# A change to a kernel

A Trainium2 kernel in Tile. Each change is traced through the code before it is run; then its result is given, and at the end why.

## The inputs

From the reference program:

~~~python
D_MODEL = 1024
BATCH = 1
SEQ = 512
DEPTH = 1
CHUNK = 64
Q_BLOCK = 128
HEAD_DIM = 64
H_DIFF = 4
H_FOX = 6
H_CHUNK = 6
N_PREV_CHUNKS = 8
REL_CLIP = 128
D_FF = 2816
CONV_WIDTH = 3
PLE_DIM = 256
EPS = 1e-6
NEG_INF = -1e30
W_DIFF = H_DIFF * HEAD_DIM
W_FOX = H_FOX * HEAD_DIM
W_CHUNK = H_CHUNK * HEAD_DIM
MIX_WIDTH = W_DIFF + W_FOX + W_CHUNK
IN_SIZES = (W_DIFF,) * 5 + (W_FOX,) * 3 + (H_FOX,) + (W_CHUNK,) * 3
IN_COLS = sum(IN_SIZES)
IN_SPLITS = tuple(int(c) for c in np.cumsum(IN_SIZES)[:-1])
ALIBI_SLOPES = tuple(2.0 ** (-8.0 * (h + 1) / H_DIFF) for h in range(H_DIFF))
kernel_name = "hymba_style_chunk_causal_hybrid_block"
_drawn_inputs = setup_inputs
def setup_inputs(seed: int = 0) -> dict:
    key = jax.random.key(seed)
    ks = jax.random.split(key, 20)
    f32 = jnp.float32
    nrm = lambda k, shape, s: jax.random.normal(k, shape, f32) * s
    gain = lambda k, shape: 1.0 + 0.05 * jax.random.normal(k, shape, f32)
    return {
        "x": jax.random.normal(ks[0], (BATCH, SEQ, D_MODEL), f32),
        "p": jax.random.normal(ks[1], (DEPTH, BATCH, SEQ, PLE_DIM), f32),
        "ln_mix": gain(ks[2], (DEPTH, D_MODEL)),
        "w_in": nrm(ks[3], (DEPTH, D_MODEL, IN_COLS), D_MODEL ** -0.5),
        "qk_gain": gain(ks[4], (DEPTH, 6, HEAD_DIM)),
        "lam_params": nrm(ks[5], (DEPTH, 4, HEAD_DIM), 0.1),
        "subln_gain": gain(ks[6], (DEPTH, HEAD_DIM)),
        "fgate_bias": jax.random.uniform(ks[7], (DEPTH, H_FOX), f32, 1.0, 4.0),
        "rel_bias": nrm(ks[8], (DEPTH, H_CHUNK, 2 * REL_CLIP + 1), 0.1),
        "w_out": nrm(ks[9], (DEPTH, MIX_WIDTH, D_MODEL), MIX_WIDTH ** -0.5),
        "ln_ffn": gain(ks[10], (DEPTH, D_MODEL)),
        "w_up": nrm(ks[11], (DEPTH, D_MODEL, 2 * D_FF), D_MODEL ** -0.5),
        "conv_w": nrm(ks[12], (DEPTH, CONV_WIDTH, 2 * D_FF), CONV_WIDTH ** -0.5),
        "conv_b": nrm(ks[13], (DEPTH, 2 * D_FF), 0.02),
        "w_down": nrm(ks[14], (DEPTH, D_FF, D_MODEL), D_FF ** -0.5),
        "ln_ple": gain(ks[15], (DEPTH, D_MODEL)),
        "w_ple_gate": nrm(ks[16], (DEPTH, D_MODEL, D_MODEL), D_MODEL ** -0.5),
        "w_ple_proj": nrm(ks[17], (DEPTH, PLE_DIM, D_MODEL), PLE_DIM ** -0.5),
    }
def setup_inputs(seed=0):
    import zlib
    import numpy as np
    out = dict(_drawn_inputs(seed))
    spreads = {}
    factors = {'subln_gain': 2.674, 'rel_bias': 8.0, 'conv_b': 4.475, 'ln_ple': 21.549}
    for name, (base, spread) in spreads.items():
        noise = np.random.default_rng([zlib.crc32(name.encode()), seed]).standard_normal(out[name].shape)
        drawn = base * np.exp(spread * noise) if base else spread * noise
        out[name] = __import__('jax').numpy.asarray(drawn.astype(out[name].dtype))
    for name, factor in factors.items():
        out[name] = (out[name] * factor).astype(out[name].dtype)
    return out
~~~

## The kernel

This version passes the check below. Parts that the changes do not touch are left out, as marked.

~~~python
from contextlib import ExitStack
import concourse.bass as bass
import concourse.tile as tile
from concourse import mybir
from concourse.masks import make_identity
from concourse._compat import with_exitstack
F32 = mybir.dt.float32
F32R = mybir.dt.float32r
BF16 = mybir.dt.bfloat16
AF = mybir.ActivationFunctionType
ALU = mybir.AluOpType
AX = mybir.AxisListType
P = 128
D = 1024
S = 512
NT = S // P
KD = D // P
HD = 64
FF = 2816
NF = FF // P
PLE = 256
EPS = 1e-6
NEG = -1e30
CLIP = 128
NREL = 2 * CLIP + 1
LAM0 = 0.2
SLOPES = [2.0 ** (-8.0 * (h + 1) / 4) for h in range(4)]
IN_COLS = 3590
C_MIX, C_QK, C_SUB, C_CONV0, C_CONV1, C_PLE, C_CONV2, C_CONVB, C_FGB, C_LAM, NSMALL = (
    0, 8, 14, 16, 60, 104, 112, 156, 200, 206, 462)
PARTS = []
# ... lines 32 to 38 left out
FG_COLS = 2432
@with_exitstack
def kernel_body(ctx: ExitStack, tc: tile.TileContext, x, xt, pt_in, small, g_ffn_in, bias_c,
                             w_in, w_out, w_up, w_down, w_ple_gate, w_ple_proj, out):
    nc = tc.nc
    def f32(ap):
        return ap.bitcast(F32)
    cp = ctx.enter_context(tc.tile_pool(name="cp", bufs=1))
    dp = ctx.enter_context(tc.tile_pool(name="dp", bufs=1, space=bass.MemoryType.DRAM))
    ps = ctx.enter_context(tc.tile_pool(name="ps", bufs=1, space=bass.MemoryType.PSUM))
    class Engine:
        def __init__(self, eng):
            self.eng, self.pinned, self.last = eng, False, None
        def __getattr__(self, op):
            def do(*a, **k):
                ins = getattr(self.eng, op)(*a, **k)
                if self.pinned:
                    tc.keep_in_program_order(ins)
                    self.last = ins.ins
                return ins
            return do
    pe, act, dve = Engine(nc.tensor), Engine(nc.scalar), Engine(nc.vector)
    def bank(tag, name):
        return ps.tile([P, 512], F32, tag=tag, bufs={"z": 2, "s": 2, "t": 3, "o": 1}[tag], name=name)
    h = cp.tile([P, NT, D], F32, tag="h", name="h")
    Th = [cp.tile([P, 4, S], F32R, tag=f"Th{g}", name=f"Th{g}") for g in range(2)]
    Tl = [cp.tile([P, 4, S], F32R, tag=f"Tl{g}", name=f"Tl{g}") for g in range(2)]
    ident = cp.tile([P, P], F32, tag="ident", name="ident")
    make_identity(nc, ident)
    nhalf = cp.tile([P, 8], F32, tag="nhalf", name="nhalf")
    dve.memset(nhalf, -0.5)
    onec = cp.tile([P, 1], F32, tag="onec", name="onec")
    dve.memset(onec, 1.0)
    rstd = cp.tile([P, NT, 4], F32, tag="rstd", name="rstd")
    WARM = 6
    cols = cp.tile([P, 206], F32, tag="cols", name="cols")
    def col(c0, i=0):
        return cols[:, c0 + i : c0 + i + 1]
    pi = ctx.enter_context(tc.tile_pool(name="pi", bufs=1))
    W = {"pool": pi, "n": 768, "raw": 4, "hi": 8, "lo": 8}
    def load_w(src_fn, nk, m, n, name, eng=dve, gain=None, later=False):
        wp, we = W["pool"], W["n"]
        raw = wp.tile([P, we], F32, tag="wraw", bufs=W["raw"], name=f"{name}_r")
        for dst, src in src_fn(raw):
            dma = nc.sync.dma_start(out=dst, in_=src)
            if later:
                tc.keep_in_program_order(dma)
        hi = wp.tile([P, we], F32R, tag="whi", bufs=W["hi"], name=f"{name}_h")
        lo = wp.tile([P, we], F32R, tag="wlo", bufs=W["lo"], name=f"{name}_l")
        hv, lv = (t[:, : nk * n].rearrange("p (k c) -> p k c", k=nk) for t in (hi, lo))
        rv = raw[:, : nk * m].rearrange("p (k c) -> p k c", k=nk)
        if later:
            def split():
                act.copy(hv[:, :, :m], rv)
                eng.tensor_tensor(out=lv[:, :, :m], in0=rv, in1=f32(hv[:, :, :m]), op=ALU.subtract)
                return hv, lv
            return split
        if eng == "dma":
# ... lines 97 to 99 left out
            return hv, lv
        if gain is not None and eng is nc.gpsimd:
            for k in range(nk):
                eng.tensor_scalar(rv[:, k], rv[:, k], gain[:, k : k + 1], 1.0, ALU.mult, ALU.mult)
        if gain is None or eng is nc.gpsimd:
            act.copy(hv[:, :, :m], rv)
            eng.tensor_tensor(out=lv[:, :, :m], in0=rv, in1=f32(hv[:, :, :m]), op=ALU.subtract)
# ... lines 107 to 111 left out
        return hv, lv
    def load_rect(w, k0, nk, c0, ncol, name, eng=dve, gain=None):
        rows = w[k0 * P : (k0 + nk) * P, c0 : c0 + ncol].rearrange("(k p) c -> p k c", p=P)
        return load_w(lambda raw: [(raw[:, : nk * ncol].rearrange("p (k c) -> p k c", k=nk), rows)],
                      nk, ncol, ncol, name, eng, gain)
    def mm3(acc, ah, al, bh, bl, first, last, **k):
        pe.matmul(acc, ah, bh, start=first, stop=False, **k)
        pe.matmul(acc, ah, bl, start=False, stop=False, **k)
        pe.matmul(acc, al, bh, start=False, stop=last, **k)
    def token_stats(t, src, junk, last=False):
        r = rstd[:, t, :]
        ins = act.activation(junk, src, AF.Square, accum_out=r[:, 0:1])
        if last:
            tc.keep_in_program_order(ins)
        nc.gpsimd.tensor_scalar(r[:, 1:2], r[:, 0:1], 1.0 / D, EPS, ALU.mult, ALU.add)
        nc.gpsimd.tensor_tensor(out=r[:, 2:3], in0=r[:, 1:2], in1=nhalf[:, 0:1], op=ALU.pow)
        nc.gpsimd.tensor_scalar(r[:, 3:4], r[:, 2:3], r[:, 2:3], 1.0 / HD, ALU.mult, ALU.mult)
    def split_cols(src, t, g, name, gain=None, tag="t"):
        pt = bank(tag, f"{name}_t{t}_{g}")
        for k in range(4):
            pe.transpose(pt[:, k * P : (k + 1) * P], src[:, k * P : (k + 1) * P], ident)
        v = pt.rearrange("p (k c) -> p k c", k=4)
        dh = Th[g][:, :, t * P : (t + 1) * P]
        dl = Tl[g][:, :, t * P : (t + 1) * P]
        if gain is None:
            act.copy(dh, v)
            dve.tensor_tensor(out=dl, in0=v, in1=f32(dh), op=ALU.subtract)
            return
        gk = [gain[:, 4 * g + k : 4 * g + k + 1] for k in range(4)]
        for k in range(4):
            act.activation(dh[:, k], v[:, k], AF.Copy, scale=gk[k])
        for k in range(4):
            dve.scalar_tensor_tensor(dl[:, k], v[:, k], gk[k], f32(dh[:, k]), ALU.mult, ALU.subtract)
    def tcol(T, k, t):
        return T[k // 4][:, k % 4, t * P : (t + 1) * P]
    p1 = tc.tile_pool(name="p1", bufs=1, side="right")
    ap = p1.__enter__()
    oall = ap.tile([P, 6, S], F32, tag="oall", name="oall")
    def in_w(j, engs=None):
        n = w_in[j].shape[3]
        name = f"{PARTS[j][0]}{'b' if PARTS[j][1] else ''}"
        def load(kk, later):
            return load_w(lambda raw: [(raw[:, : 2 * n].rearrange("p (k c) -> p k c", k=2), w_in[j][kk])],
                          2, n, n, f"{name}_{kk}", engs[kk] if engs else dve, later=later)
        return [lambda later=False, kk=kk: load(kk, later) for kk in range(KD // 2)]
    XB = [oall[:, i, :] for i in range(3)]
    XB += [ap.tile([P, S], F32, tag=tag, bufs=n, name=f"xb{tag}{i}") for tag, n in (("bias", 3), ("fbias", 2)) for i in range(n)]
    WA = h[:, 1:, :].rearrange("p t c -> p (t c)").rearrange("p (k c) -> p k c", k=KD)
    def load_k(k, eng=nc.sync):
        tc.keep_in_program_order(nc.sync.dma_start(out=XB[k], in_=xt[k]))
        tc.keep_in_program_order(eng.dma_start(out=WA[:, k], in_=w_in[0][k // 2][:, k % 2, :]))
    def load_x(t):
        tc.keep_in_program_order(nc.sync.dma_start(out=h[:, t, :], in_=x[t * P : (t + 1) * P, :]))
# ... lines 165 to 174 left out
    def warm(n):
        for _ in range(n):
            pe.transpose(wm[:, 0:P], ident, ident)
    UP, DN = slice(0, HD), slice(HD, P)
    HALF = (UP, DN)
    KL = [[ap.tile([P, S], F32R, tag=f"kl{b}{i}", name=f"kl{b}{i}") for i in range(2)] for b in range(2)]
    KL_FREE = list(KL)
# ... lines 182 to 186 left out
    DONE = set()
    def done(*key):
        DONE.add(key)
    def need(*keys):
        for key in keys:
            assert key in DONE, key
    def stats(t):
        token_stats(t, h[:, t, :], ap.tile([P, D], BF16, tag="e3", bufs=2, name=f"n1_sq{t}"))
        done("n", t)
    warm(WARM)
    z0 = [bank("zzss"[t], f"A0_z{t}") for t in range(NT)]
    def first_products():
        for k in range(KD):
            n = 384
            if k % 2 == 0:
                wh, wl = (pi.tile([P, 768], F32R, tag=f"w{q}", bufs=W[q], name=f"A0_{k // 2}_{q}") for q in ("hi", "lo"))
# ... lines 203 to 230 left out
    fgb = ap.tile([P, 6], F32, tag="fgb", name="fgb")
    tc.keep_in_program_order(nc.gpsimd.dma_start(out=fgb, in_=small[:, C_FGB : C_FGB + 6]))
    lam_t = ap.tile([P, 4, HD], F32, tag="e1", bufs=2, name="lam_t")
    tc.keep_in_program_order(nc.gpsimd.dma_start(out=lam_t, in_=small[:, C_LAM : C_LAM + 256].rearrange("p (j c) -> p j c", j=4)))
    gq = cp.tile([P, 8], F32, tag="gq", name="gq")
# ... lines 236 to 245 left out
    X = {}
    def lam_init():
        lam_p = ap.tile([P, 2, HD], F32, tag="e0", bufs=2, name="lam_p")
        dve.tensor_tensor(out=lam_p[:, 0, :], in0=lam_t[:, 0, :], in1=lam_t[:, 1, :], op=ALU.mult)
        dve.tensor_tensor(out=lam_p[:, 1, :], in0=lam_t[:, 2, :], in1=lam_t[:, 3, :], op=ALU.mult)
        lam_s = ap.tile([P, 4], F32, tag="lams", name="lam_s")
        dve.tensor_reduce(out=lam_s[:, 0:2], in_=lam_p, axis=AX.X, op=ALU.add)
        act.activation(lam_s[:, 2:4], lam_s[:, 0:2], AF.Exp)
        nlam = ap.tile([P, 1], F32, tag="nlam", name="nlam")
        dve.tensor_tensor(out=nlam, in0=lam_s[:, 3:4], in1=lam_s[:, 2:3], op=ALU.subtract)
        nc.gpsimd.tensor_scalar(nlam, nlam, -LAM0, 1.0, ALU.add, ALU.mult)
        X["nlam"] = nlam
    fg = oall[:, 3, :].rearrange("p (t c) -> p t c", t=NT)
    dve.memset(fg, 0.0)
    def qk_sums(z, t, name):
        sq = ap.tile([P, 2 * P], F32, tag="sq", bufs=1, name=f"{name}_sq{t}")
        act.activation(sq, z[:, 0 : 2 * P], AF.Square)
        rs = ap.tile([P, 8], F32, tag="rs", bufs=3, name=f"{name}_rs{t}")
        dve.tensor_reduce(out=rs[:, 0:4], in_=sq.rearrange("p (g c) -> p g c", c=HD), axis=AX.X, op=ALU.add)
        nc.gpsimd.tensor_scalar(rs[:, 0:4], rs[:, 0:4], rstd[:, t, 3:4], EPS, ALU.mult, ALU.add)
        nc.gpsimd.tensor_tensor(out=rs[:, 4:8], in0=rs[:, 0:4], in1=nhalf[:, 0:4], op=ALU.pow)
        return rs
    def qk_scale(z, zn, t, rs):
        dve.scalar_tensor_tensor(zn[:, t, :].rearrange("p (g c) -> p g c", c=HD),
                                       z[:, 0 : 2 * P].rearrange("p (g c) -> p g c", c=HD), rstd[:, t, 2:3],
                                       rs[:, 4:8].unsqueeze(2).broadcast_to([P, 4, HD]), ALU.mult, ALU.mult)
    def feature_cols(zn, j, name):
        pt = bank("t", f"{name}_p")
        for t in range(NT):
            pe.transpose(pt[:, t * P : (t + 1) * P], zn[:, t, j * P : (j + 1) * P], ident)
        return pt
    def move(dst, src):
        nc.gpsimd.tensor_scalar(dst, f32(src), 1.0, 1.0, ALU.mult, ALU.mult)
    def split_q(zn, g, name):
        pt = feature_cols(zn, 0, name)
        q0, q1 = (ap.tile([P, S], F32R, tag="q", bufs=4, name=f"{name}_q{i}") for i in range(2))
        lo = ap.tile([P, S], F32R, tag="ql", bufs=1, name=f"{name}_ql")
        act.activation(q0, pt, AF.Identity, scale=g)
        dve.scalar_tensor_tensor(lo, pt, g, f32(q0), ALU.mult, ALU.subtract)
        move(q1[DN], q0[DN])
        move(q0[DN], lo[UP])
        move(q1[UP], lo[DN])
        return q0, q1
    def split_k(zn, g, name):
        pt = feature_cols(zn, 1, name)
        k0, k1 = (ap.tile([P, S], F32R, tag="k", bufs=4, name=f"{name}_k{i}") for i in range(2))
        kl = KL_FREE.pop(0)
        act.activation(k0, pt, AF.Identity, scale=g)
        for hh in range(2):
            c = HALF[hh]
            dve.scalar_tensor_tensor(kl[hh][c, :], pt[c, :], g[c, :], f32(k0[c, :]), ALU.mult, ALU.subtract)
        move(k1[DN], k0[DN])
        move(k1[UP], k0[DN])
        move(k0[DN], k0[UP])
        return (k0, k1), kl
    GAIN = {"A": 0, "B": 2, "C": 4}
    V, QK, ZN = {}, {}, {}
    def project(ws, n, t, z, evac, prefetch):
        for k in range(KD):
            wh, wl = ws[k // 2]
            mm3(z[:, :n], tcol(Th, k, t), tcol(Tl, k, t), wh[:, k % 2, :], wl[:, k % 2, :], k == 0, k == KD - 1)
            if k < KD - 1:
                yield
        evac()
        for w in prefetch:
            w()
        yield
    def in_unit(pr, part, n, t, ws, prefetch):
        name = f"{pr}{'b' if part else ''}"
        if t == 0:
            ZN[pr, part] = ap.tile([P, NT, 2 * P], F32, tag="zn", bufs=2, name=f"{name}_zn")
            if part == 0:
                V[pr] = ap.tile([P, NT, 2 * P], F32R, tag="V", bufs=3, name=f"{pr}_V")
# ... lines 319 to 322 left out
        def evac():
            if part == 0:
                v = V[pr]
                vh = bass.AP(v.tensor, v[:, t, :].offset, [v.ap[0], [192, 2], [1, HD]])
                zv = z[:, 2 * P : 3 * P].rearrange("p (g c) -> p g c", c=HD)
                act.activation(vh, zv, AF.Copy, scale=rstd[:, t, 2:3])
                dve.scalar_tensor_tensor(v[:, t, HD : HD + P].rearrange("p (g c) -> p g c", c=HD), zv,
                                               rstd[:, t, 2:3], f32(vh), ALU.mult, ALU.subtract)
            elif n > 2 * P:
                dve.scalar_tensor_tensor(fg[:, t, 0:6], z[:, 2 * P : 2 * P + 6], rstd[:, t, 2:3], fgb,
                                               ALU.mult, ALU.add)
            return qk_sums(z, t, name)
        def evac_done(rs=None):
            qk_scale(z, ZN[pr, part], t, rs or evac())
            done("in", pr, part, t)
# ... lines 338 to 340 left out
    def qk_cols(pr, part):
        need(*(("in", pr, part, t) for t in range(NT)))
        g = GAIN[pr[0]]
        zn = ZN[pr, part]
        q = split_q(zn, gq[:, g : g + 1], f"{pr}_q{part}")
        yield
        QK[pr, part] = (q, *split_k(zn, col(C_QK, g + 1), f"{pr}_k{part}"))
        yield
    fk_d = dp.tile([6, S], F32, tag="fk_d", name="fk_d")
    fq = ap.tile([P, NT, 8], F32, tag="fq", name="fq")
    def forget_cumsum():
        need(*(("in", "A0", 1, t) for t in range(NT)))
        xv = fg[:, :, 0:6]
        fa = ap.tile([P, NT, 6], F32, tag="fa", name="fa")
# ... lines 355 to 362 left out
        fs = ap.tile([P, S], F32, tag="bias", bufs=3, name="fs")
        ones = ap.tile([P, S], F32, tag="bias", bufs=3, name="f_ones")
        nc.gpsimd.memset(ones, 1.0)
        dve.tensor_tensor_scan(fs, ones, pf, 0.0, ALU.mult, ALU.add)
        nf = ap.tile([6, S], F32, tag="bias", bufs=3, name="nf")
# ... lines 368 to 376 left out
    ptc = [ap.tile([P, S], F32R, tag=f"ptc{b}", name=f"ptc{b}") for b in range(2)]
    for b in range(2):
        act.activation(ptc[b][:, 0:P], ident, AF.Copy, scale=0.0)
    def head_bias(kind, hd):
        tb = ap.tile([P, S], F32, tag="bias", bufs=3, name=f"bias_{kind}{hd}")
# ... lines 382 to 390 left out
        dg = ap.tile([P, S], F32, tag="fbias", bufs=2, name=f"dg_{hd}")
# ... lines 392 to 395 left out
    def softmax_map(m, hh, qb, bias, rowb, name):
        L = (qb + 1) * P
        N = max(L, 256)
# ... lines 399 to 403 left out
        e = ap.tile([P, L], F32, tag=f"e{qb}", bufs=2, name=f"{name}_e")
        st = ap.tile([P, 4], F32, tag="st", bufs=12, name=f"{name}_st")
# ... lines 406 to 418 left out
    BIAS, PROB, PT, O, PTC_OF = {}, {}, {}, {}, []
# ... lines 420 to 442 left out
    def prob_cols(pr, hh):
        probs = PROB[pr, hh]
        tiles = []
        for kb in range(2):
# ... lines 447 to 450 left out
            th = ap.tile([P, S], F32R, tag="pth", bufs=3, name=f"{pr}_{hh}_pth{kb}")
            tl = ap.tile([P, S], F32R, tag="ptl", bufs=3, name=f"{pr}_{hh}_ptl{kb}")
# ... lines 453 to 469 left out
    def values(pr, hh):
# ... lines 471 to 486 left out
        tmp = ap.tile([P, S], F32, tag="otmp", bufs=1, name=f"{pr}_{hh}_ot")
# ... lines 488 to 492 left out
    def kind_done(pr):
        return pr[0] != "A"
    def subln(pr):
        need(("o_raw", pr, 0), ("o_raw", pr, 1))
        o = O[pr]
        sq = ap.tile([P, S], F32, tag="otmp", bufs=1, name=f"{pr}_osq")
        act.activation(sq, o, AF.Square)
        pm = bank("o", f"{pr}_pm")
        pe.matmul(pm, bones, sq, start=True, stop=True)
        mt = ap.tile([P, S], F32, tag="fbias", bufs=2, name=f"{pr}_mt")
        dve.tensor_scalar(mt, pm, 1.0 / HD, EPS, ALU.mult, ALU.add)
        y = ap.tile([P, S], F32, tag="fbias", bufs=2, name=f"{pr}_y")
# ... lines 505 to 511 left out
        done("o", pr, 1)
        yield
    def split_o(k0, k1, c, eng=dve):
        need(*(("o", pairs[k], hh) for k in range(k0, k1) for hh in range(2)))
        if c.stop == S:
            for k in range(k0, k1):
                done("split", k)
        g, ks = k0 // 4, slice(k0 % 4, (k1 - 1) % 4 + 1)
        o = oall[:, k0 % 6 : (k1 - 1) % 6 + 1, c]
        act.copy(Th[g][:, ks, c], o)
        eng.tensor_tensor(out=Tl[g][:, ks, c], in0=o, in1=f32(Th[g][:, ks, c]), op=ALU.subtract)
    def out_unit(n, t, ks, wts, prefetch):
        acc = bank("s" if n and ks[0] else "z", f"wo_{ks[0]}_{n}_{t}")
        for k in ks:
            mm3(acc, tcol(Th, k, t), tcol(Tl, k, t), wts[k][0][:, 0], wts[k][1][:, 0], k == ks[0], k == ks[-1])
            if k != ks[-1]:
                yield
        hv = h[:, t, n * S : (n + 1) * S]
        dve.tensor_tensor(out=hv, in0=hv, in1=acc, op=ALU.add)
        for w in prefetch:
            w()
        yield
    pairs = ["A0", "A1", "B0", "B1", "B2", "C0", "C1", "C2"]
    steps = {}
    def at(slot, gen, *args, start=1, early=0):
        steps.setdefault(slot, []).append((start, early, gen, args))
    def step(early, g):
        if early:
            with tc.high_priority(offset=early):
                next(g)
        else:
            next(g)
    def run(fill, todo):
        todo = [(start, early, gen(*args)) for start, early, gen, args in todo]
        for j in range(8):
            next(fill, None)
            while todo and j >= todo[0][0]:
                try:
                    step(*todo[0][1:])
                    break
                except StopIteration:
                    todo.pop(0)
        for _ in fill:
            pass
        for _, early, g in todo:
            try:
                while True:
                    step(early, g)
            except StopIteration:
                pass
    T = {
        "A0a": (6, 1), "A0b": (9, 3),
        "fc": (10, 0), "A1a": (15, 2), "A1b": (17, 0), "A0s01": (10, 4), "A0s02": (10, 7),
        "A0p0": (12, 6), "A0s11": (12, 6), "A0v0": (13, 6), "A0s12": (13, 5), "A0p1": (16, 2), "A0v1": (16, 7),
        "A0n": (17, 2), "A1s01": (18, 1), "A1s02": (18, 5), "A1p0": (20, 5), "A1s11": (21, 0), "A1v0": (21, 7),
        "A1s12": (21, 5), "A1p1": (23, 1), "A1v1": (24, 5), "A1n": (27, 2), "B0a": (22, 0), "B0s0": (24, 0),
        "B0s1": (24, 1), "B0p0": (25, 0), "B0v0": (25, 1), "B0p1": (26, 0), "B0v1": (26, 7), "B1a": (24, 2),
        "B1s0": (25, 2), "B1s1": (26, 1), "B1p0": (27, 1), "B1v0": (28, 2), "B1p1": (28, 3), "B1v1": (29, 1),
        "B2a": (28, 4), "B2s0": (29, 5), "B2s1": (30, 4), "B2p0": (30, 7), "B2v0": (32, 1), "B2p1": (32, 1),
        "B2v1": (33, 3), "C0a": (32, 6), "C0s0": (33, 5), "C0s1": (34, 4), "C0p0": (34, 4), "C0v0": (35, 7),
        "C0p1": (36, 0), "C0v1": (36, 4), "C1a": (36, 3), "C1s0": (37, 5), "C1s1": (38, 4), "C1p0": (38, 6),
        "C1v0": (40, 0), "C1p1": (40, 0), "C1v1": (40, 6), "C2a": (40, 2), "C2s0": (41, 3), "C2s1": (42, 1),
        "C2p0": (42, 1), "C2v0": (43, 3), "C2p1": (43, 7), "C2v1": (44, 7), "wA0b": (0, 0), "wA1a": (2, 0),
        "wA1b": (2, 0), "wB0a": (2, 0), "wB1a": (2, 0), "wB2a": (2, 0), "wC0a": (2, 0), "wC1a": (2, 0),
        "wC2a": (2, 0), "wO0": (0, 0), "wO1": (0, 4), "wO6": (0, 4),
    }
    EARLY = {"C1s1": 40, "B1v0": 80, "C0s1": 40, "C2v0": 80, "C1p0": 80, "B2s0": 40, "B0p1": 10, "B0p0": 10, "A0b": 10, "C2v1": 40, "B1p1": 20, "C1s0": 80, "A1b": 10, "A0v1": 40, "C0v1": 10, "C2a": 20, "A1v1": 80, "C2p1": 20, "A1p0": 40, "B2v0": 40, "B0a": 10, "A0s12": 80, "B0v0": 40, "B1s1": 20, "A1s11": 80, "B1p0": 10, "A0s11": 40, "B0s1": 80, "C2p0": 20, "B0s0": 40, "C0p1": 40, "C2s1": 20, "A0s02": 80, "B2a": 20, "A0n": 40, "A1s12": 40, "C0v0": 20, "A0s01": 20, "B2s1": 10}
    def add(key, gen, *args):
        at(T[key][0], gen, *args, start=T[key][1], early=EARLY.get(key, 0))
    def lo_by(key, n):
        a, b = T["w" + key]
        return ([dve] * n + [nc.gpsimd] * min(b, n) + ["dma"] * min(a, n))[-n:]
    add("A0a", qk_cols, "A0", 0)
    add("A0b", qk_cols, "A0", 1)
    add("fc", forget_cumsum)
    add("A1a", qk_cols, "A1", 0)
    add("A1b", qk_cols, "A1", 1)
    for pr in ("A0", "A1"):
        add(pr + "s01", scores, pr, 0, (0, 1))
# ... lines 591 to 607 left out
    for k in steps:
        steps[k].sort(key=lambda x: x[0])
    pe.pinned = True
    wo = {}
    WO_BY = {(k, n): e for n in range(2) for k, e in enumerate(lo_by(f"O{n}", 6))}
    WO_BY.update(zip([(6, 0), (6, 1), (7, 0), (7, 1)], lo_by("O6", 4)))
    def wo_load(k, n):
        def load():
            wo[k, n] = load_rect(w_out, k, 1, n * S, S, f"wo{k}_{n}", WO_BY[k, n])
        return load
    slot = 0
    slot = 4
    act.pinned = dve.pinned = True
    ws_b = first_products()
    act.pinned = dve.pinned = False
    first_done = act.last, dve.last
    lam_init()
    def load_next(f, nxt, j):
        if j > 1:
            nxt.append(f())
            return
        with tc.issue_after(first_done[0]), tc.issue_after(first_done[1]):
            nxt.append(f())
    ws = ws_b
    for j, (pr, part, *_) in enumerate(PARTS[1:], 1):
        n = w_in[j].shape[3]
        nxt = []
        if j + 1 < len(PARTS):
            q = PARTS[j + 1]
            pre = [[lambda f=f, j=j: load_next(f, nxt, j)] for f in in_w(j + 1, lo_by(q[0] + "ab"[q[1]], 4))]
        else:
            pre = [[wo_load(k, 0) for k in ks] for ks in ((0, 1), (2, 3), (4,), (5,))]
# ... lines 640 to 663 left out
    def last_out(t):
        for n in range(2):
            for _ in out_unit(n, t, (6, 7), {k: wo[k, n] for k in (6, 7)}, []):
                pass
    p1.__exit__(None, None, None)
    mp = ctx.enter_context(tc.tile_pool(name="mp", bufs=1, side="right", reuse_waits="tile"))
    def mtmp(dt, m, name):
        return mp.tile([P, S * m], dt, tag="conv", bufs=8, name=name)
    pproj = mp.tile([P, NT, D], F32, tag="pproj", name="pproj")
    g_ffn = mp.tile([P, D], F32, tag="gain", name="g_ffn")
    nc.sync.dma_start(out=g_ffn, in_=g_ffn_in)
    HN = {}
    def ffn_norm(t):
        token_stats(t, h[:, t, :], mtmp(BF16, 2, f"n2_sq{t}"))
        HN[t] = []
        for g in range(2):
            c = slice(g * S, (g + 1) * S)
            hn = mtmp(F32, 1, f"n2_hn{t}_{g}")
            dve.scalar_tensor_tensor(hn, h[:, t, c], rstd[:, t, 2:3], g_ffn[:, c], ALU.mult, ALU.mult)
            HN[t].append(hn)
    def ffn_cols(t):
        for g in range(2):
            split_cols(HN[t][g], t, g, "n2")
    pT, WPP = [], {}
    def ple_cols():
        pin = mp.tile([P, 2, S], F32, tag="pin", bufs=2, name="pin")
        nc.sync.dma_start(out=pin, in_=pt_in.rearrange("k p c -> p k c"))
        for k in range(2):
            pt = pin[:, k]
            th = mp.tile([P, S], F32R, tag=f"pTh{k}", name=f"pTh{k}")
            tl = mp.tile([P, S], F32R, tag=f"pTl{k}", name=f"pTl{k}")
            act.copy(th, pt)
            dve.tensor_tensor(out=tl, in0=pt, in1=f32(th), op=ALU.subtract)
            pT.append((th, tl))
    def ple_load(n):
        WPP[n] = []
        hi = mp.tile([P, 2, S], F32R, tag="gain", name=f"wpp{n}_h")
        lo = mp.tile([P, 2, S], F32R, tag="gainrow", name=f"wpp{n}_l")
        for k in range(2):
            raw = pi.tile([P, 768], F32, tag="wraw", bufs=4, name=f"wpp{k}_{n}_r")[:, :S]
            nc.sync.dma_start(out=raw, in_=w_ple_proj[k * P : (k + 1) * P, n * S : (n + 1) * S])
            act.copy(hi[:, k], raw)
            nc.gpsimd.tensor_tensor(out=lo[:, k], in0=raw, in1=f32(hi[:, k]), op=ALU.subtract)
            WPP[n].append((hi[:, k : k + 1], lo[:, k : k + 1]))
    def ple_unit(n, t):
        acc = bank("zs"[t % 2], f"pp_{n}_{t}")
        for k in range(2):
            a, b = (o[:, t * P : (t + 1) * P] for o in pT[k])
            mm3(acc, a, b, WPP[n][k][0][:, 0], WPP[n][k][1][:, 0], k == 0, k == 1)
        act.copy(pproj[:, t, n * S : (n + 1) * S], acc)
    U, UW = {}, {}
    def load_up(f):
        eng = nc.gpsimd if f == 0 else dve
        def load(c0, nk, name, eng):
            return load_w(lambda raw: [(raw[:, : nk * P], w_up[f][:, c0 * P : (c0 + nk) * P])], nk, P, P, name, eng)
        w6 = [load(6 * g, 6, f"wu{c}", eng) for g, c in enumerate((f, NF + f))]
        w2 = load(12, 4, f"wu{f}_2", dve)
        for g, c in enumerate((f, NF + f)):
            UW[c] = [tuple(w[:, k] for w in w6[g]) for k in range(6)] + [tuple(w[:, 2 * g + k] for w in w2) for k in range(2)]
    def up_part(f, c):
        if f not in UW:
            load_up(f)
        if f not in U:
            U[f] = bank("z" if f < NF else "s", f"u{f}")
        for k in range(KD):
            hi, lo = UW[f][k]
            mm3(U[f][:, c], hi, lo, Th[k // 4][:, k % 4, c], Tl[k // 4][:, k % 4, c], k == 0, k == KD - 1)
    def conv(f):
        u = U[f]
        c = mp.tile([P, S], F32, tag="conv", bufs=8, name=f"c{f}")
        act.activation(c, u, AF.Identity, scale=col(C_CONV2, f), bias=col(C_CONVB, f))
        dve.scalar_tensor_tensor(c[:, 1:], u[:, : S - 1], col(C_CONV1, f), c[:, 1:], ALU.mult, ALU.add)
        dve.scalar_tensor_tensor(c[:, 2:], u[:, : S - 2], col(C_CONV0, f), c[:, 2:], ALU.mult, ALU.add)
        return c
    def ff_half(fs, a, n=2):
        c = slice(a * S // n, (a + 1) * S // n)
        for f in fs:
            up_part(f, c)
            yield
            up_part(NF + f, c)
            yield
    def ff_act(f):
        cg, cv = conv(f), conv(NF + f)
        act.activation(cg, cg, AF.Silu)
        dve.tensor_tensor(out=cg, in0=cg, in1=cv, op=ALU.mult)
        G[f] = cg
    L1A, L2A, L2B, L3, L1, L2, L4 = range(7)
    H = S // 2
    G, LEFT = {}, {}
    def left_tiles(name):
        return tuple(mp.tile([P, 7, H], F32R, tag=tag, bufs=3, name=f"{name}_{tag}") for tag in ("ah", "al"))
    def left(key, r1, r2, hl):
        hi, lo = hl
        tt = dve.tensor_tensor
        sm = mp.tile([P, 4, H], F32, tag="pin", bufs=2, name=f"sm_{key}")
        tt(out=sm[:, 0], in0=r1[:, :H], in1=r1[:, H:], op=ALU.subtract)
        tt(out=sm[:, 1], in0=r1[:, H:], in1=r2[:, H:], op=ALU.add)
        act.copy(hi[:, L1A], r1[:, :H])
        act.copy(hi[:, L2A : L2B + 1], r2.rearrange("p (j c) -> p j c", j=2))
        tt(out=sm[:, 2], in0=sm[:, 1], in1=r1[:, :H], op=ALU.subtract)
        tt(out=sm[:, 3], in0=r2[:, :H], in1=sm[:, 2], op=ALU.subtract)
        ins = act.copy(hi[:, L3:], sm)
        tt(out=lo[:, L1A], in0=r1[:, :H], in1=f32(hi[:, L1A]), op=ALU.subtract)
        tt(out=lo[:, L2A : L2B + 1], in0=r2.rearrange("p (j c) -> p j c", j=2), in1=f32(hi[:, L2A : L2B + 1]), op=ALU.subtract)
        ins_lo = tt(out=lo[:, L3:], in0=sm, in1=f32(hi[:, L3:]), op=ALU.subtract)
        LEFT[key] = hl
        return ins.ins, ins_lo.ins
    def right_load(w, r0, npr, n, name, raws=None):
        raw = {}
        for i, j in ((0, 0), (0, 1), (1, 1), (1, 0)):
            raw[i, j] = raws[2 * i + j] if raws else pi.tile([P, 768], F32, tag="wraw", bufs=4, name=f"{name}_r{i}{j}")
            src = bass.AP(w.tensor, w[(r0 + i) * P : (r0 + i) * P + 1, n * S + j * H : n * S + j * H + H].offset,
                          [[D, P], [2 * P * D, npr], [1, H]])
            nc.sync.dma_start(out=raw[i, j][:, : npr * H].rearrange("p (q c) -> p q c", q=npr), in_=src)
        return {k: v[:, : npr * H] for k, v in raw.items()}, npr, name
    BLOCKS = ("a1", "t1", "b2", "t2", "t3", "a2", "t4")
    def right(loaded, on_dve=("a1",)):
        res = [{} for _ in loaded]
        for what in BLOCKS:
            for i in range(len(loaded)):
                right_step(res[i], *loaded[i], what, on_dve)
        return res
    def right_step(w, raw, npr, name, what, on_dve=()):
        def split(r, tag):
            hi = pi.tile([P, 768], F32R, tag="whi", bufs=8, name=f"{name}_{tag}h")
            lo = pi.tile([P, 768], F32R, tag="wlo", bufs=8, name=f"{name}_{tag}l")
            act.copy(hi[:, : npr * H], r)
            dve.tensor_tensor(out=lo[:, : npr * H], in0=r, in1=f32(hi[:, : npr * H]), op=ALU.subtract)
            return tuple(t[:, : npr * H].rearrange("p (q c) -> p q c", q=npr) for t in (hi, lo))
        def sub(dst, a, b):
            eng = dve if what in on_dve else nc.gpsimd
            eng.tensor_tensor(out=dst, in0=a, in1=b, op=ALU.subtract)
        a1, b1, a2, b2 = raw[0, 0], raw[0, 1], raw[1, 0], raw[1, 1]
        src, ri = {"a1": (a1, 0), "t1": (a1, 4), "b2": (b2, 2), "t2": (b2, 5), "t3": (b1, 6), "a2": (a2, 1), "t4": (a2, 3)}[what]
        w[ri] = split(src, what)
        if what == "a1":
            sub(a1, b1, a1)
        if what == "t1":
            sub(b1, b2, b1)
        if what == "b2":
            sub(b2, b2, a1)
        if what in ("a2", "t2") and 1 in w and 5 in w:
            sub(a2, a2, b2)
    PRODUCTS = ((L1A, 0, "X", True), (L1, 4, "Y", True), (L2, 5, "X", False), (L4, 2, "Y", False),
                (L3, 6, "X", False), (L2A, 1, "Z", True), (L2B, 3, "X", False))
    def seven(name, groups, take, order=None):
        accs, seen = {}, [0] * 7
        for j, i in order or [(j, i) for j in range(7) for i in range(len(groups))]:
            li, ri, an, begins = PRODUCTS[j]
            if begins and not seen[j]:
                accs[an] = bank("o" if an == "Y" else "t", f"{name}_{an}")
            keys, wts = groups[i]
            last = seen[j] == len(groups) - 1
            for q, key in enumerate(keys):
                hi, lo = LEFT[key]
                for t in range(2):
                    c = slice(t * P, (t + 1) * P)
                    mm3(accs[an][:, t * H : (t + 1) * H], hi[:, li, c], lo[:, li, c], wts[ri][0][:, q], wts[ri][1][:, q],
                        begins and not seen[j] and q == 0 and t == 0, last and q == len(keys) - 1, skip_group_check=True)
            seen[j] += 1
            if last:
                take(j, accs[an])
    LAST = [(j, 0) for j in (0, 1, 2, 5, 3, 4, 6)]
    def hblk(b, n, j):
        return h[:, 2 * b : 2 * b + 2, n * S + j * H : n * S + (j + 1) * H]
    def pv(t):
        return t.rearrange("p (b c) -> p b c", b=2)
    def down(fs, n, after=None, order=None):
        wts = right([right_load(w_down, fs[0], len(fs) // 2, n, f"wd{fs[0]}_{n}")])[0]
        def add(b, j, v):
            dve.tensor_tensor(out=hblk(b, n, j), in0=hblk(b, n, j), in1=pv(v), op=ALU.add)
        def take(j, acc):
            for b, c in {0: ((0, 0),), 1: ((1, 1),), 2: ((0, 1),), 3: ((0, 1),), 4: ((1, 1),), 5: ((0, 0),), 6: ((1, 0),)}[j]:
                add(b, c, acc)
            if after is not None:
                after(j)
        seven(f"dn{fs[0]}_{n}", [(range(fs[0], fs[-1], 2), wts)], take, order)
    ple_cols()
    WPP[0] = [load_rect(w_ple_proj, k, 1, 0, S, f"wpp{k}_0", nc.gpsimd) for k in range(2)]
    last_out(0)
    ffn_norm(0)
    last_out(1)
    ffn_norm(1)
    last_out(2)
    ffn_norm(2)
    ffn_cols(0)
    last_out(3)
    ffn_norm(3)
    ffn_cols(1)
    for t in range(NT):
        ple_unit(0, t)
    for j, _ in enumerate(ff_half((0, 1), 0)):
        if j in (0, 2):
            ffn_cols(2 + j // 2)
    for _ in ff_half((0, 1), 1):
        pass
    def left_pair(f, tiles=None):
        left(f, G[f], G[f + 1], tiles or left_tiles(f"g{f}"))
    def up(f):
        for _ in ff_half((f,), 0, 1):
            pass
        ff_act(f)
    for f in (0, 1):
        ff_act(f)
    left_pair(0)
    for f in range(2, 7):
        up(f)
        if f % 2:
            left_pair(f - 1)
    for n in range(2):
        down(range(0, 6), n)
    for f in range(7, 13):
        up(f)
        if f % 2:
            left_pair(f - 1)
    for n in range(2):
        down(range(6, 12), n)
    for f in range(13, 19):
        up(f)
        if f % 2:
            left_pair(f - 1)
    down(range(12, 18), 0)
    up(19)
    down(range(12, 18), 1)
    left_pair(18)
    ple_load(1)
    for f in (20, 21):
        up(f)
    left_pair(20)
    for t in range(NT):
        ple_unit(1, t)
    def cols3(t, g):
        split_cols(h[:, t, g * S : (g + 1) * S], t, g, "n3", tag="s")
    def after(j):
        if j == 2:
            for t in range(NT):
                cols3(t, 0)
        if j == 4:
            for t in range(2):
                cols3(t, 1)
    WG = []
    def gate_load(n):
        WG.append([])
        for k in range(KD):
            hi, lo = load_rect(w_ple_gate, k, 1, n * S, S, f"wg{k}_{n}", gain=col(C_PLE, k))
            WG[n].append((hi[:, 0], lo[:, 0]))
    down(range(18, 22), 0)
    down(range(18, 22), 1, after, LAST)
    for n in range(2):
        gate_load(n)
        for t in range(NT):
            acc = bank("z", f"pg_{n}_{t}")
            for k in range(KD):
                mm3(acc, tcol(Th, k, t), tcol(Tl, k, t), *WG[n][k], k == 0, k == KD - 1)
            if n == 0 and t == 0:
                for i in (2, 3):
                    cols3(i, 1)
                for i in range(NT):
                    token_stats(i, h[:, i, :], mtmp(BF16, 2, f"n3_sq{i}"))
            y = mtmp(F32, 1, f"y{n}_{t}")
            c = slice(n * S, (n + 1) * S)
            act.activation(y, acc, AF.Sigmoid, scale=rstd[:, t, 2:3])
            dve.tensor_tensor(out=y, in0=y, in1=pproj[:, t, c], op=ALU.mult)
            dve.tensor_tensor(out=y, in0=y, in1=h[:, t, c], op=ALU.add)
            nc.sync.dma_start(out=out[t * P : (t + 1) * P, c], in_=y)
_OUTS = [((1, 512, 1024), 'float32')]
def lay_out(inputs, np):
    a = {k: np.asarray(v) for k, v in inputs.items()}
    x, w_in = a["x"][0], a["w_in"][0]
    rows = [a["ln_mix"][0].reshape(KD, P), np.tile(a["qk_gain"][0], (1, 2)), np.tile(a["subln_gain"][0], (2, 2)),
            a["conv_w"][0, 0].reshape(2 * NF, P), a["conv_w"][0, 1].reshape(2 * NF, P), a["ln_ple"][0].reshape(KD, P),
            a["conv_w"][0, 2].reshape(2 * NF, P), a["conv_b"][0].reshape(2 * NF, P),
            np.repeat(a["fgate_bias"][0][:, None], P, 1), np.repeat(a["lam_params"][0].reshape(256, 1), P, 1)]
    res = {"x": x, "xt": x.T.reshape(KD, P, S), "pt_in": a["p"][0, 0].T.reshape(2, P, S),
           "small": np.concatenate(rows).T, "g_ffn_in": np.repeat(a["ln_ffn"][0][None], P, 0)}
    u = np.clip(384 + np.arange(P)[:, None] - np.arange(S)[None, :], -CLIP, CLIP) + CLIP
    res["bias_c"] = a["rel_bias"][0][:, u]
    for j, (_, _, c0, stride, n, extra) in enumerate(PARTS):
        c = np.concatenate([np.arange(P) + c0 + stride * g for g in range(n)] + [np.arange(extra) + FG_COLS])
        res[f"w_in{j}"] = w_in[:, c].reshape(KD // 2, 2, P, len(c)).transpose(0, 2, 1, 3)
    res["w_out"] = a["w_out"][0]
    u = a["w_up"][0].reshape(KD, P, 2, NF, P).transpose(3, 1, 2, 0, 4)
    res["w_up"] = np.concatenate([u[:, :, :, :6].reshape(NF, P, 12 * P), u[:, :, :, 6:].reshape(NF, P, 4 * P)], 2)
    res["w_down"], res["w_ple_gate"], res["w_ple_proj"] = a["w_down"][0], a["w_ple_gate"][0], a["w_ple_proj"][0]
    return {k: np.ascontiguousarray(v) for k, v in res.items()}
def kernel(**inputs):
    import numpy as _np
    import concourse.bacc as _bacc
    import concourse.tile as _tile
    from concourse import mybir as _mybir
    from concourse.bass_utils import run_bass_kernel_spmd as _run
    nc = _bacc.Bacc("TRN2", target_bir_lowering=False, num_devices=1)
    arrays, args = {}, {}
    for name, a in lay_out(inputs, _np).items():
        arrays[f"in_{name}_dram"] = a
        args[name] = nc.dram_tensor(f"in_{name}_dram", a.shape, _mybir.dt.from_np(a.dtype), kind="ExternalInput").ap()
    args["w_in"] = [args.pop(f"w_in{j}") for j in range(len(PARTS))]
    for i, (shape, dtype) in enumerate(_OUTS):
        dt = _mybir.dt.from_np(_np.dtype(dtype))
        args["out"] = nc.dram_tensor(f"out_{i}_dram", shape, dt, kind="ExternalOutput").ap()[0]
    with _tile.TileContext(nc, schedule_with_timeline_sim=True) as tc:
        kernel_body(tc, **args)
    r = _run(nc, [arrays], core_ids=[0])
    got = tuple(r.results[0][f"out_{i}_dram"] for i in range(len(_OUTS)))
    return got[0]
~~~

## The check

Each version is built for the chip and then run in the instruction-level simulator with its race detector on. The run must end, and the outputs must be finite and agree with the reference within bounds. A version can fail by a data race, a semaphore race, a deadlock, NaN or inf, wrong values, a read of memory that it has not written, or a refusal by the build. The simulator fills memory that was never written with NaN and refuses most reads of bytes that still belong to an earlier tile. Tile gives a tile its slot at its first write; tiles of one tag take their slots in the order in which the code first writes them, while other ready work may be reordered; a deadlock over slots is found when the kernel is built.

## Change 1, to the kernel above

~~~diff
--- before.py
+++ after.py
@@ -52,9 +52,9 @@
         def __getattr__(self, op):
             def do(*a, **k):
                 ins = getattr(self.eng, op)(*a, **k)
+                self.last = getattr(ins, "ins", None)
                 if self.pinned:
                     tc.keep_in_program_order(ins)
-                    self.last = ins.ins
                 return ins
             return do
     pe, act, dve = Engine(nc.tensor), Engine(nc.scalar), Engine(nc.vector)
@@ -768,13 +768,11 @@
         ins_lo = tt(out=lo[:, L3:], in0=sm, in1=f32(hi[:, L3:]), op=ALU.subtract)
         LEFT[key] = hl
         return ins.ins, ins_lo.ins
-    def right_load(w, r0, npr, n, name, raws=None):
+    def right_load(r0, npr, n, name, raws=None):
         raw = {}
         for i, j in ((0, 0), (0, 1), (1, 1), (1, 0)):
             raw[i, j] = raws[2 * i + j] if raws else pi.tile([P, 768], F32, tag="wraw", bufs=4, name=f"{name}_r{i}{j}")
-            src = bass.AP(w.tensor, w[(r0 + i) * P : (r0 + i) * P + 1, n * S + j * H : n * S + j * H + H].offset,
-                          [[D, P], [2 * P * D, npr], [1, H]])
-            nc.sync.dma_start(out=raw[i, j][:, : npr * H].rearrange("p (q c) -> p q c", q=npr), in_=src)
+            nc.sync.dma_start(out=raw[i, j][:, : npr * H], in_=w_down[r0 // 6][n, i, j])
         return {k: v[:, : npr * H] for k, v in raw.items()}, npr, name
     BLOCKS = ("a1", "t1", "b2", "t2", "t3", "a2", "t4")
     def right(loaded, on_dve=("a1",)):
@@ -823,21 +821,43 @@
             seen[j] += 1
             if last:
                 take(j, accs[an])
-    LAST = [(j, 0) for j in (0, 1, 2, 5, 3, 4, 6)]
     def hblk(b, n, j):
         return h[:, 2 * b : 2 * b + 2, n * S + j * H : n * S + (j + 1) * H]
     def pv(t):
         return t.rearrange("p (b c) -> p b c", b=2)
-    def down(fs, n, after=None, order=None):
-        wts = right([right_load(w_down, fs[0], len(fs) // 2, n, f"wd{fs[0]}_{n}")])[0]
-        def add(b, j, v):
-            dve.tensor_tensor(out=hblk(b, n, j), in0=hblk(b, n, j), in1=pv(v), op=ALU.add)
-        def take(j, acc):
-            for b, c in {0: ((0, 0),), 1: ((1, 1),), 2: ((0, 1),), 3: ((0, 1),), 4: ((1, 1),), 5: ((0, 0),), 6: ((1, 0),)}[j]:
-                add(b, c, acc)
-            if after is not None:
-                after(j)
-        seven(f"dn{fs[0]}_{n}", [(range(fs[0], fs[-1], 2), wts)], take, order)
+    ADDS = {0: ((0, 0),), 1: ((1, 1),), 2: ((0, 1),), 3: ((0, 1),), 4: ((1, 1),), 5: ((0, 0),), 6: ((1, 0),)}
+    def add_h(n, j, acc):
+        for b, c in ADDS[j]:
+            dve.tensor_tensor(out=hblk(b, n, c), in0=hblk(b, n, c), in1=pv(acc), op=ALU.add)
+    def down(fs, n):
+        wts = right([right_load(fs[0], len(fs) // 2, n, f"wd{fs[0]}_{n}")])[0]
+        seven(f"dn{fs[0]}_{n}", [(range(fs[0], fs[-1], 2), wts)], lambda j, acc: add_h(n, j, acc))
+    def last_right(fs):
+        raws = [pi.tile([P, 768], F32, tag="wraw", bufs=4, name=f"wdl0_r{i}") for i in range(4)], [mtmp(F32, 1, f"wdl1_r{i}") for i in range(4)]
+        loaded = [right_load(fs[0], len(fs) // 2, n, f"wdl{n}", raws[n]) for n in range(2)]
+        res = [{} for _ in loaded]
+        for what in ("a1", "a2", "t1", "b2", "t2", "t3", "t4"):
+            for n in range(2):
+                right_step(res[n], *loaded[n], what, ("a1",))
+            if what == "a2":
+                yield
+        yield res
+    def last_down(fs, wts, after):
+        accs = [{}, {}]
+        for j in (0, 5, 1, 2, 3, 4, 6):
+            li, ri, an, begins = PRODUCTS[j]
+            for n in range(2):
+                if begins:
+                    accs[n][an] = bank({"X": "z", "Y": "s", "Z": "t"}[an], f"dl{n}_{an}")
+                acc = accs[n][an]
+                for q, f in enumerate(range(fs[0], fs[-1], 2)):
+                    hi, lo = LEFT[f]
+                    for t in range(2):
+                        c = slice(t * P, (t + 1) * P)
+                        mm3(acc[:, t * H : (t + 1) * H], hi[:, li, c], lo[:, li, c], wts[n][ri][0][:, q], wts[n][ri][1][:, q],
+                            begins and q == 0 and t == 0, q == len(fs) // 2 - 1, skip_group_check=True)
+                add_h(n, j, acc)
+            after(j)
     ple_cols()
     WPP[0] = [load_rect(w_ple_proj, k, 1, 0, S, f"wpp{k}_0", nc.gpsimd) for k in range(2)]
     last_out(0)
@@ -846,11 +866,13 @@
     ffn_norm(1)
     last_out(2)
     ffn_norm(2)
+    for t in range(2):
+        ple_unit(0, t)
     ffn_cols(0)
     last_out(3)
     ffn_norm(3)
     ffn_cols(1)
-    for t in range(NT):
+    for t in range(2, NT):
         ple_unit(0, t)
     for j, _ in enumerate(ff_half((0, 1), 0)):
         if j in (0, 2):
@@ -887,28 +909,30 @@
     down(range(12, 18), 1)
     left_pair(18)
     ple_load(1)
-    for f in (20, 21):
-        up(f)
+    up(20)
+    wdl = last_right(range(18, 22))
+    next(wdl)
+    behind = act.last, dve.last
+    for _ in ff_half((21,), 0, 1):
+        pass
+    with tc.issue_after(behind[0]), tc.issue_after(behind[1]):
+        ff_act(21)
     left_pair(20)
     for t in range(NT):
         ple_unit(1, t)
     def cols3(t, g):
-        split_cols(h[:, t, g * S : (g + 1) * S], t, g, "n3", tag="s")
+        split_cols(h[:, t, g * S : (g + 1) * S], t, g, "n3")
     def after(j):
-        if j == 2:
-            for t in range(NT):
-                cols3(t, 0)
-        if j == 4:
+        if j in (4, 6):
             for t in range(2):
-                cols3(t, 1)
+                cols3(t, j == 6)
     WG = []
     def gate_load(n):
         WG.append([])
         for k in range(KD):
             hi, lo = load_rect(w_ple_gate, k, 1, n * S, S, f"wg{k}_{n}", gain=col(C_PLE, k))
             WG[n].append((hi[:, 0], lo[:, 0]))
-    down(range(18, 22), 0)
-    down(range(18, 22), 1, after, LAST)
+    last_down(range(18, 22), next(wdl), after)
     for n in range(2):
         gate_load(n)
         for t in range(NT):
@@ -917,7 +941,8 @@
                 mm3(acc, tcol(Th, k, t), tcol(Tl, k, t), *WG[n][k], k == 0, k == KD - 1)
             if n == 0 and t == 0:
                 for i in (2, 3):
-                    cols3(i, 1)
+                    for g in range(2):
+                        cols3(i, g)
                 for i in range(NT):
                     token_stats(i, h[:, i, :], mtmp(BF16, 2, f"n3_sq{i}"))
             y = mtmp(F32, 1, f"y{n}_{t}")
@@ -944,7 +969,11 @@
     res["w_out"] = a["w_out"][0]
     u = a["w_up"][0].reshape(KD, P, 2, NF, P).transpose(3, 1, 2, 0, 4)
     res["w_up"] = np.concatenate([u[:, :, :, :6].reshape(NF, P, 12 * P), u[:, :, :, 6:].reshape(NF, P, 4 * P)], 2)
-    res["w_down"], res["w_ple_gate"], res["w_ple_proj"] = a["w_down"][0], a["w_ple_gate"][0], a["w_ple_proj"][0]
+    for f in range(0, NF, 6):
+        w = a["w_down"][0][f * P : (f + 6) * P]
+        w = w.reshape(-1, 2, P, 2, 2, S // 2).transpose(3, 1, 4, 2, 0, 5)
+        res[f"w_down{f // 6}"] = w.reshape(2, 2, 2, P, -1)
+    res["w_ple_gate"], res["w_ple_proj"] = a["w_ple_gate"][0], a["w_ple_proj"][0]
     return {k: np.ascontiguousarray(v) for k, v in res.items()}
 def kernel(**inputs):
     import numpy as _np
@@ -957,6 +986,7 @@
     for name, a in lay_out(inputs, _np).items():
         arrays[f"in_{name}_dram"] = a
         args[name] = nc.dram_tensor(f"in_{name}_dram", a.shape, _mybir.dt.from_np(a.dtype), kind="ExternalInput").ap()
+    args["w_down"] = [args.pop(f"w_down{i}") for i in range((NF + 5) // 6)]
     args["w_in"] = [args.pop(f"w_in{j}") for j in range(len(PARTS))]
     for i, (shape, dtype) in enumerate(_OUTS):
         dt = _mybir.dt.from_np(_np.dtype(dtype))
~~~

### Trace

1. Hunks in order.
   - `Engine.do` sets `self.last` on every call, not only while pinned.
   - `right_load` loses `w` and loads `w_down[r0 // 6][n, i, j]` into `raw[:, : npr * H]`; tag `wraw`, or tiles passed in.
   - `down` loses `after` and `order`; `add_h`, `last_right` and `last_down` are new. They touch tags `wraw` (4), `whi`/`wlo` (8 each), `conv` (8), and PSUM tags z, s, t.
   - `ple_unit(0, t)` is divided around `ffn_cols(0)` and `last_out(3)`.
   - Before the last FFN column, `next(wdl)` comes between `up(20)` and the products of column 21, and `ff_act(21)` is issued after `behind`.
   - `cols3` moves to tag t, `after` fires at j = 4 and 6, and the gate loop transposes both halves for tokens 2 and 3.
   - `lay_out` emits `w_down0..3`, and `kernel` gathers them into a list.

2. `Engine.last`. `first_done = act.last, dve.last` is read directly after `act.pinned = dve.pinned = False`. The last act and dve calls before that came from `first_products`, partly left out, with both pinned. The value is then the same last pinned instruction. `behind` reads the last act and dve calls of the a1/a2 steps, both of which are engine instructions. Closed.

3. Host layout of w_down. For f = 0 there are 768 rows: reshape (3, 2, 128, 2, 2, 256) on axes (q, i, p, n, j, c), transposed to (n, i, j, p, q, c), and reshaped to (2, 2, 2, 128, 768). For f = 18 there are 512 rows left: q = 2 and the last axis is 512. The old AP took row (r0 + i + 2q)·128 + p and column n·512 + j·256 + c, the same element. `r0 // 6` for 0, 6, 12, 18 gives 0, 1, 2, 3, and `(NF + 5) // 6` is 4. The destination width `npr * H` is 768 or 512, so shapes agree. Closed by the transpose.

4. Does the new block order a1, a2, t1, b2, t2, t3, t4 keep the algebra? a2 is split while raw, giving w[1]; 5 is not yet in w, so nothing is subtracted. t1 splits b1−a1, then b1 becomes b2−b1. b2 is split raw, then becomes b2−(b1−a1). At t2, w[5] is set, and `1 in w and 5 in w` holds, so a2 −= b2. t3 splits b2−b1 and t4 splits the new a2. These are the same seven operands. Closed by that condition.

5. `last_down` results. Order 0, 5, 1, 2, 3, 4, 6: X begins at j=0, Z at 5, Y at 1. X then takes 2, 4, 6 and Y takes 3, the same cumulative order inside X and Y as in `LAST`. By the end of j=3, blocks (0,0) and (0,1) are complete, so `after(4)` may read tokens 0 and 1; n=0 supplies cols3(t, 0) and n=1 supplies cols3(t, 1). Block (1,0) ends at j=6, ahead of tokens 2 and 3 in the gate loop.
   PSUM: X takes both z slots, Y both s, Z two of three t, which leaves banks for the transposes. One bank's `start` is issued only at q = 0, t = 0, and the second half's columns find their bits cleared. The Trainium skill's PSUM page states that such a `first_mm` clears the whole bank and that later writes there overwrite where the bit is clear. Closed.

6. Conv slots. `wdl1_r0..3` take 4; G[20] holds 1; `conv(21)` and `conv(43)` take 2. That is 7 of 8, with older tiles released by `left_pair(18)`. No obstacle here.

7. `wraw` slots around `next(wdl)`. The first `next` runs
   `raws = [pi.tile([P, 768], F32, tag="wraw", bufs=4, name=f"wdl0_r{i}") for i in range(4)], ...`
   and both `right_load` calls, whose DMAs are the first writes. The four `wdl0_r` tiles hold all four `wraw` slots. Steps a1 and a2 run for n = 0, 1, then the generator yields.
   Accesses of the n=0 raws still to come at that point:
   - a1: split in t1, and read by `sub(b2, b2, a1)` in step b2.
   - b1: split in t1, rewritten there, split in t3.
   - b2: read in t1, split in b2 and t2, read by the subtraction at t2.
   - a2: written at t2, split at t4.
   So none of the four can be released at the yield.

8. What runs next in code: `for _ in ff_half((21,), 0, 1)` calls `up_part(21, c)`. Is column 21 loaded earlier? `load_up(20)` fills only UW[20] and UW[42], and no other call names 21. So `load_up(21)` runs here and makes three `wraw` tiles (`wu21_r`, `wu43_r`, `wu21_2_r`) plus three `whi` and three `wlo`. Each raw is first written by `nc.sync.dma_start(out=dst, in_=src)`, which needs a slot that only a finished `wdl0_r` tile can give.

9. Can a `wdl0_r` tile finish first? The earliest is a1, which needs t1 and b2. Those steps lie after the second `next(wdl)`, and their splits write new `whi` and `wlo` tiles. Tiles of one tag are first written in code order, so `wdl0_t1h` follows the `whi` tiles of wu21, wu43 and wu21_2. The first write of wu21's `whi` is `act.copy(hv[:, :, :m], rv)`, which reads `wu21_r`.
   The ring: the `wu21_r` DMA waits for a `wdl0_r` release; that release waits for the t1 split; the t1 split's `whi` follows wu21's `whi`; wu21's `whi` waits for the `wu21_r` DMA.

10. Could another path break it, for example a load pool other than `pi`? `W = {"pool": pi, "n": 768, "raw": 4, ...}` is the only printed setting; load_w is partly left out, but its tile lines are printed with `W["pool"]`. A second pool of that size hardly fits: pi is 20 × 3072 = 61440 bytes, the printed mp tags total 100352, and h with Th and Tl totals 49152. That is already 210944 of about 212992 usable, so wu21 shares pi's `wraw`.
   If the order of first writes were loosened, t1 and b2 would fill the remaining `whi` slots (4 + 4 = 8). A ninth would need a1's products, which `pe.pinned` puts behind the products of column 21. That also gives no exit.

11. Remaining spots. Fourteen `whi` tiles against 8 slots in `last_right` would drain as j=0 and j=5 free a1 and a2, were column 21 done. The divided `ple_unit(0, t)` needs only `pT` and `WPP[0]`, both loaded earlier. `issue_after(behind)` points `ff_act(21)` at act and dve splits of a1/a2, which precede it and wait for nothing later. None of these fails ahead of step 9.

12. Weighing. The layout, algebra, banks and conv slots close. The slot ring of steps 7 to 9 is independent of the schedule: four `wraw` slots are held by tiles whose last readers wait, through the order of first writes in `whi`, for a load that needs one of those slots. The build's slot check is expected to meet it before any value is computed, so the forecast is a deadlock over slots.

Verdict before the run: it deadlocks (chance of passing: 4 in 100).

### Result

The version deadlocked.

~~~text
DeadlockException: Deadlock detected!
Tile wu21_r_6971 (needed by I-6972, InstDMACopy from kernel.py::83) is waiting for a slot of tag 'wraw' of pool 'pi' (bufs=4); all of that tag's slots are held by wdl0_r0_6937, wdl0_r1_6938, wdl0_r2_6939, wdl0_r3_6940.
If the tiles on a line above must be live at the same time, raise bufs= for their tag or give some of them another tag.
  line 994, in kernel: with _tile.TileContext(nc, schedule_with_timeline_sim=True) as tc:
~~~

## Trying a fix

Steps 7 to 9 found this fault: `wu21_r` is the refused tile, and `wdl0_r0` to `wdl0_r3` hold all four `wraw` slots. A repair must load column 21 before the first `next(wdl)`; calling `load_up(21)` there keeps the early a1/a2 splits.

~~~diff
--- before.py
+++ after.py
@@ -911,4 +911,5 @@
     ple_load(1)
     up(20)
+    load_up(21)
     wdl = last_right(range(18, 22))
     next(wdl)
~~~

`up_part` then finds 21 and 43 in `UW`, and the three column-21 raws are freed by their own splits before the `wdl0_r` tiles need slots. New risk: three weight tiles plus four a1/a2 tiles hold 7 of 8 `whi` and `wlo` slots until column 21's products. The later ten drain as column 21, j=0, j=5 and j=1 finish. Space is unchanged; a hidden race or left-out line remains possible, but a pass is likely. Chance of passing: 87 in 100.

The patched version passed the check.

The pass confirms that loading column 21 first removes the cycle; the patched version was not run on a chip. It cures the fault with one line and keeps the early a1/a2 splits. It gives up issuing the `wdl0_r` loads ahead of column 21's. "before the `wdl0_r` tiles need slots" is too strong: those that find no free slot wait for column 21's splits. "A repair must load column 21 before the first `next(wdl)`" is too strong as well: the message also offers more slots or another tag for some of the holding tiles, and neither was run here. By the printed counts, the call could likely also stand before `up(20)`.

## Why change 1 failed

The rule that decides the case is that tiles of one tag take slots in code order, and that a slot comes free only after its tile's last access. The check's text gives the first half; the second holds because Tile makes the release of a tile depend on all of its accesses, and it agrees with the holders in the message. Before the change, each `right_load` ran together with all seven `BLOCKS`, with no column load between.

On a chip. The build stops while the instructions are being ordered, so no program exists and nothing reaches a chip.

The trace in hindsight. The forecast was right, and steps 7 to 9 decided it. A line of step 7 is false: it says that b1 is split in t1, but t1 splits the a1 tile (`"t1": (a1, 4)`), and b1 is only read and rewritten there by `sub(b1, b2, b1)` and split in t3. It still has accesses after the yield, so the conclusion of step 7 stands. Step 11's count is short: the slots that j=0 and j=5 free bring 12 of the 14 `whi` tiles in, and the two of t4 also need the slots that j=1 frees.

Step 10's view that wu21 uses pi's `wraw`, with load_w partly left out, is settled by the pool that the message names. The message does not print the `whi` leg of the ring in step 9; that leg rests on the printed lines. Step 2 leaned on first_products, partly left out. The patched version shares the layout, block order and PSUM use of steps 3 to 5, and its pass supports them in the simulator.

To carry over. When tiles hold every slot of a tag at some point in the code, a generator's yield for example, list each tile's remaining accesses and check whether any of them waits, through data, an engine's order or the order of another tag, for a later tile of the same tag, one made by a lazy load such as `load_up` included.
